# Two-branch block: windowed attention and delta-rule recurrence, gated merge, residual output

A Trainium2 kernel in Tile, and a series of changes to it. Each change is traced through the code, then its result is given.

The kernel first runs `deltanet()`, which normalises the input, splits operands into F16 high and low parts and leaves per-block results in DRAM tiles such as `hdr`, `obd` and `zad`. A second phase walks four head pairs and six blocks of 512 tokens; each call of `slot` interleaves projection matmuls, stages of up to four attention units and deferred work that `at` files under a slot number and a phase name. `TP`, `VP` and `SP` are pinned, so the instructions issued through each of them keep the order in which the code issues them. A drain loop then finishes the remaining units while `merged` multiplies the first 256-token chunk by the branch weights, and `output` forms seven block products per chunk and adds the residual. Tiles of one tag share a pool's slots, and a tile waits for a slot until the readers of an earlier holder are done.

## The inputs

The reference program's inputs, by name, type and shape:

~~~text
x_prompt: float32 [1, 1024, 1024]
x_sample: float32 [1, 2048, 1024]
norm_g: float32 [1, 1024]
w_in: float32 [1, 1024, 6160]
attn_q_norm_g: float32 [1, 64]
attn_k_norm_g: float32 [1, 64]
attn_rpb: float32 [1, 8, 15, 31]
dn_conv_w: float32 [1, 5, 1536]
dn_a_log: float32 [1, 2, 4]
dn_dt_bias: float32 [1, 2, 4]
dn_norm_g: float32 [1, 128]
w_branch_a: float32 [1, 512, 1024]
w_branch_b: float32 [1, 512, 1024]
w_out: float32 [1, 1024, 1024]
~~~

## The kernel

This version passes the check below. Parts that the changes do not touch are left out, as marked.

~~~python
from contextlib import ExitStack
import numpy as np
import concourse.bass as bass
import concourse.tile as tile
from concourse import bass_isa, mybir
F32 = mybir.dt.float32
F16 = mybir.dt.float16
BF16 = mybir.dt.bfloat16
I32 = mybir.dt.int32
AF = mybir.ActivationFunctionType
ALU = mybir.AluOpType
AX = mybir.AxisListType
PSUM = bass.MemoryType.PSUM
DRAM = bass.MemoryType.DRAM
MUL, ADD, SUB, MAX, MIN = ALU.mult, ALU.add, ALU.subtract, ALU.max, ALU.min
D = 1024
EPS = 1e-6
NEG = -1e30
SEQS = (("s", 2048), ("p", 1024))
BLK = 512
NB = 6
QA, KA, VA, ZA, QB, KB, VB, ZB, BA, GA, GB = 0, 512, 1024, 1536, 2048, 2560, 3072, 3584, 4096, 4112, 5136
# ... lines 23 to 34 left out
def emit(nc, tc, x_prompt, x_sample, norm_g, w_in, attn_q_norm_g, attn_k_norm_g, attn_rpb, dn_conv_w, dn_a_log,
         dn_dt_bias, dn_norm_g, w_branch_a, w_branch_b, w_out, cst, y_prompt, y_sample):
    class Pinned:
        def __init__(self, eng, on=False):
            self.eng, self.on, self.last, self.cost = eng, on, None, 0.0
        def pin(self, on):
            self.on, self.last = on, None
        def __getattr__(self, name):
            f = getattr(self.eng, name)
            def call(*a, **k):
# ... lines 45 to 47 left out
                elif name == "matmul":
                    n = int(np.prod(a[2].shape[1:]))
                    self.cost += n / 256 if a[2].dtype == F16 else max(0.8, n / 48)
                else:
                    self.cost += 100 + max(int(np.prod(x.shape[1:])) for x in list(a) + list(k.values()) if hasattr(x, "shape"))
                if self.on:
                    if self.last is not None:
                        tc.add_manual_dep(i.ins, self.last.ins.name,
                                          mybir.DependencyInfo(mybir.DependencyClass.NoSync, mybir.DependencyReason.DATA),
                                          reason="order")
                    self.last = i
                return i
            return call
    V, S, G, T, SY = (Pinned(e) for e in (nc.vector, nc.scalar, nc.gpsimd, nc.tensor, nc.sync))
    win = w_in[0]
    def pool(name, bufs=1, side=None, space=None):
        kw = {}
        if space is not None:
            kw["space"] = space
        if side is not None:
            kw["side"] = side
        p = tc.tile_pool(name=name, bufs=bufs, **kw)
        return p, p.__enter__()
    def close(p):
        p.__exit__(None, None, None)
    p_dr, dr = pool("dr", space=DRAM)
    p_cp, cp = pool("cp")
    ident = cp.tile([128, 128], F32, name="ident")
    SY.dma_start(ident, cst[:, 0:128])
    pg = cp.tile([128, 1], F32, name="pg")
    def pow2(m, p, s, k, V=V):
        V.tensor_scalar_max(m, m, 1e-30)
        V.tensor_scalar(p.bitcast(I32), m.bitcast(I32), 0x7F800000, None, op0=ALU.bitwise_and)
        V.tensor_scalar(s.bitcast(I32), p.bitcast(I32), -1.0, float((254 + k) << 23), op0=MUL, op1=ADD)
    def rpow(out, in_, halves, n):
        G.tensor_tensor(out, in_, halves[:, 0:1].to_broadcast([128, n]), op=ALU.pow)
    mhalf = cp.tile([128, 1], F32, name="mhalf")
    G.memset(mhalf, -0.5)
    def allmax(sm, m2, m, ps):
        n = m.shape[1]
        for a in range(0, n, ps[2]):
            c = min(ps[2], n - a)
            pm = ps[0].tile([128, ps[2], 128], F32, name="pm", tag=ps[1])
# ... lines 91 to 93 left out
    def amax(m, t):
        V.tensor_reduce(m, t.rearrange("p k c -> p (k c)"), axis=AX.X, op=MAX, apply_absolute_value=True)
    def whl(hi, lo, st, s):
        S.activation(hi, st, AF.Identity, scale=s)
        V.scalar_tensor_tensor(lo, in0=st, scalar=s, in1=hi, op0=MUL, op1=SUB)
# ... lines 99 to 103 left out
    HB = BLK // 2
    hdr = [dr.tile([128, 2, 2, 8, HB], F16, name=f"hdr{b}") for b in range(NB)]
    obd = [dr.tile([512, BLK], F32, name=f"obd{b}") for b in range(NB)]
    zad = [dr.tile([512, BLK], F32, name=f"zad{b}") for b in range(NB)]
    szd = [dr.tile([512, BLK], F32, name=f"szd{b}") for b in range(NB)]
    gtd = [dr.tile([16, 128, HB], F32, name=f"gtd{i}") for i in range(2 * NB)]
# ... lines 110 to 112 left out
    def opn(*a, **k):
        q, t = pool(*a, **k)
        stk.append(q)
        return t
    abp = cp.tile([128, 8], F32, name="abp")
    pab, po_, sab, so_ = (abp[:, i:i + 1] for i in range(4))
    wt0 = dr.tile([128, 6 * 1024], F16, name="wt0")
    ud = dr.tile([48, 120, 32], F32, name="ud")
    gg, pq, npq = (cp.tile([128, 1], F32, name=n) for n in ("gg", "pq", "npq"))
    zf = cp.tile([128, 8], F32, name="zf")
    def deltanet():
        SLOTS, UNITS, MOST, FIRST, LAST = 7, 34.0, 3000, (0, 4), (3, 5)
        sm = opn("sm", bufs=4)
        dcp = opn("dcp")
        wdp = opn("wdp", bufs=8)
        slot = opn("slot", bufs=SLOTS)
        wk = opn("wk", bufs=2)
        ps_tr = opn("ps_tr", bufs=2, space=PSUM)
# ... lines 131 to 134 left out
        TR = (ps_tr, "tr", 4)
# ... lines 136 to 138 left out
        def at(n, f, *a):
            later.setdefault(sn + n, []).append((f, a))
        def end(f, *a):
            ends_.append((f, a))
        def mid(f, *a):
            mids.append((f, a))
        def go(c, g):
            gens[c].append([sn, g])
        def advance(cs, most=None):
            for c in cs:
                for x in list(gens[c]):
                    if x[0] <= sn and (most is None or max(V.cost, S.cost) < most):
                        r = next(x[1], "end")
                        if r == "end":
                            gens[c].remove(x)
                        else:
                            x[0] = sn + (r or 1)
        def fill(u):
            while T.cost < u:
                if not next(filler, 0):
                    return
        def step_slot():
            nonlocal sn
            T.cost = V.cost = S.cost = 0.0
            for f, a in later.pop(sn, ()):
                f(*a)
            launch()
            advance("S")
            fill(0.25 * UNITS)
            advance("I")
            fill(0.5 * UNITS)
            advance("WH")
            advance("O", MOST)
            fill(0.75 * UNITS)
            for f, a in mids:
                f(*a)
            mids.clear()
            for f, a in ends_:
                f(*a)
            ends_.clear()
            advance("F")
            fill(UNITS)
            sn += 1
        class Tile:
            def __init__(self, kind, i, c, h=0):
                self.kind, self.i, self.c, self.h, self.left, self.w, self.w_, self.half = kind, i, c, h, 12, None, None, 0
        GT = [(GA, GB)[i % 2] + 128 * (i // 2) for i in range(16)]
        gtile = iter([Tile("g", i, c) for i, c in enumerate(GT)])
        OFF = (0, 0, 0, 0, 3, 5, 7, 9)
        streams = [[Tile("r", i, c + 128 * h, h) for h in range(4)] for i, c in ((1, KB), (0, QB), (2, VB))]
        streams += [[Tile("z", i, c + 128 * h, h) for h in range(4)] for i, c in enumerate((ZB, ZA))]
        streams += [[next(gtile) for _ in range(4)] for _ in range(3)]
        for s in streams[:4]:
            s.append(next(gtile))
        tiles = [t for p in range(5) for s in streams for t in s[p:p + 1]]
        NT = len(tiles)
        for n, t in enumerate(tiles):
            t.n = n
        wsc, wfc = (dcp.tile([128, NT + 5], F32, name=n) for n in ("wsc", "wfc"))
        wm2 = dcp.tile([128, NT + 20, 2], F32, name="wm2")
        WD = 1
        c1 = dcp.tile([128, 8], F32, name="c1")
        gs, fba, dng, gm, dngz = c1[:, 0:1], c1[:, 1:2], c1[:, 2:3], c1[:, 3:4], c1[:, 4:8]
        grow = slot.tile([128, D], F32, name="grow", tag="KQ")
        mask = dcp.tile([128, 2, 128], BF16, name="mask")
        mask_ = slot.tile([128, 256], F32, name="mask_", tag="IT")
        ones = dcp.tile([128, 8], F32, name="ones")
        Q64 = dcp.tile([128, 4, 64], F32, name="Q64")
# ... lines 207 to 209 left out
        cw = dcp.tile([128, 60], F32, name="cw")
        nal = dcp.tile([128, 8], F32, name="nal")
        dtb = dcp.tile([128, 8], F32, name="dtb")
        def small():
            cwr = wk.tile([60, 128], F32, name="cwr", tag="gr", bufs=1)
# ... lines 215 to 221 left out
            cw_ps = ps_tr.tile([128, 512], F32, name="cw_ps", tag="tr")
# ... lines 223 to 227 left out
        def load_x(g):
            xt = slot.tile([128, D], F32, name="xt", tag="IT")
            SY.dma_start(xt, blk_src[g // 4][128 * (g % 4):128 * (g % 4) + 128, :])
            return xt
        def rms(xt):
            jk = slot.tile([128, D], BF16, name="jk", tag="Vt")
            ss = sm.tile([128, 2], F32, name="ss")
# ... lines 235 to 240 left out
        def normalise(xt, rs):
            V.scalar_tensor_tensor(xt, in0=xt, scalar=rs, in1=grow, op0=MUL, op1=MUL)
        def transposed(xt, hh, t0):
            pts = []
            for half in range(2):
                pt = ps_sc.tile([128, 4, 128], F32, name="pt", tag="sc")
# ... lines 247 to 252 left out
        def low_part(pts, hh, hl, t0):
            for half, pt in enumerate(pts):
                ks = slice(4 * half, 4 * half + 4)
                V.tensor_tensor(hl[:, ks, t0:t0 + 128], pt, hh[:, ks, t0:t0 + 128], op=SUB)
        def half_tiles():
            return tuple(hp.tile([128, 8, HB], F16, name=n) for n in ("hh", "hl"))
        ahead = []
        def rows():
            def group(g):
                if x2:
                    xt, rs = x2.pop(0)
                else:
                    xt = load_x(g)
# ... lines 266 to 271 left out
            for g in range(2, 24):
                while len(gens["H"]) + len(ahead) + len(live) > 4:
                    yield
                go("H", group(g))
                if g > 3:
                    yield
        def rows_h():
            for n in range(1, 12):
                while n > 1 and rel.get(n - 2, sn) >= sn:
                    yield
                t = half_tiles()
                b, j = divmod(n, 2)
                for i in range(2):
                    while not ahead:
                        yield
                    g, xt = ahead.pop(0)
                    pts = transposed(xt, t[0], 128 * i)
                    end(low_part, pts, *t, 128 * i)
# ... lines 290 to 293 left out
        def cols(c, n=128):
            return win[:, c:c + n].rearrange("(k p) c -> p k c", p=128)
        def factors(a, b, ts):
            n = b - a
            m3 = sm.tile([128, 3, 8], F32, name="wma", bufs=2)
# ... lines 299 to 302 left out
            for c in range(0, n, 4):
                pm = ps_tr.tile([128, 4, 128], F32, name="pm", tag="tr")
# ... lines 305 to 321 left out
        def both(g):
            for _ in g:
                pass
        def two(t, st):
            w = wdp.tile([128, 2, 8, 128], F16, name="w")
# ... lines 327 to 331 left out
        def staged(src, k):
            n = src.shape[0] // 256
            st = wk.tile([128, n, src.shape[1]], F32, name="wst", tag="xt", bufs=2)
# ... lines 335 to 341 left out
        def split_tile(t, old, k):
# ... lines 343 to 346 left out
            if t.w_ is None:
                t.w_ = wdp.tile([128, 2, 8, 128], F16, name="w")
# ... lines 349 to 356 left out
        wba = [dcp.tile([128, 8, 16], F16, name=f"wba{i}") for i in range(2)]
        def load_first(t, tag):
            t.st = slot.tile([128, 8, 128], F32, name="wst", tag=tag)
            SY.dma_start(t.st, cols(t.c))
# ... lines 361 to 372 left out
        sb = wk.tile([128, 8, 16], F32, name="sb", tag="raw1")
# ... lines 374 to 380 left out
        def bias_table():
            gq2, gk2 = sm.tile([128, 1], F32, name="gq2", bufs=1), sm.tile([128, 1], F32, name="gk2", bufs=1)
# ... lines 383 to 385 left out
            rp = wk.tile([120, 64], F32, name="rp", tag="gr", bufs=1)
# ... lines 387 to 410 left out
        def weights(k):
            def max_(*a):
                yield from maximum(*a, k)
                maxed[k] += 1
# ... lines 415 to 446 left out
            m1 = sm.tile([128, 2], F32, name="am1", bufs=1)
            V.tensor_reduce(m1[:, 0:1], wm2[:, NT + 1:NT + 9], axis=AX.XY, op=MAX)
            V.tensor_reduce(m1[:, 1:2], wm2[:, NT + 9:NT + 17], axis=AX.XY, op=MAX)
            m3 = sm.tile([128, 3], F32, name="am4", bufs=1)
            V.tensor_reduce(m3, wm2[:, NT + 17:NT + 20], axis=AX.X, op=MAX)
            yield
            m2 = sm.tile([128, 2], F32, name="am2", bufs=1)
# ... lines 454 to 456 left out
            m2 = sm.tile([128, 3], F32, name="am3", bufs=1)
            allmax(sm, m2, m3, TR)
            s3 = sm.tile([128, 3], F32, name="as3", bufs=1)
            pow2(m2, abp[:, 4:7], s3, 14)
            for j, c in enumerate((QA, KA, VA)):
                while streams[4 + j][3].left:
                    yield
                wt = wdp.tile([128, 2, 8, 128], F16, name="w")
# ... lines 465 to 473 left out
        ba = dcp.tile([128, 8, 16], F32, name="ba")
        def halfbank():
            if not banks:
                t = ps_mm.tile([128, 2, HB], F32, name="pp", tag="mm")
# ... lines 478 to 500 left out
        def evacuate(t, n, pp):
            b, j = divmod(n, 2)
            f = wfc[:, t.n:t.n + 1]
            if t.kind == "r":
                if j == 0:
                    raws[t.h, b, t.i] = wk.tile([128, BLK + 4], F32, name=f"raw{t.i}")
# ... lines 507 to 511 left out
            th = wk.tile([128, HB], F32, name="thz", bufs=3)
# ... lines 513 to 585 left out
        def tables(u):
            be, al = ba[:, :, 0:8], ba[:, :, 8:16]
            def tl(name, bufs=3):
                return wk.tile([128, 8, 8], F32, name=name, bufs=bufs)
# ... lines 590 to 593 left out
            tmp = slot.tile([128, 8, 128], F32, name="tmp", tag="IT")
# ... lines 595 to 616 left out
            pc = ps_tr.tile([128, 2, 8, 8], F32, name="pc", tag="tr")
# ... lines 618 to 629 left out
            pr = ps_tr.tile([128, 128], F32, name="pr", tag="tr")
            T.transpose(pr[:64, :], gc.rearrange("p a b -> p (a b)"), ident)
            gr = wk.tile([64, 128], F32, name="gr", tag="gr", bufs=1)
# ... lines 633 to 636 left out
            gd = dr.tile([8, 8, 128], F32, name=f"gd{u}")
# ... lines 638 to 643 left out
            def __init__(self, raw, g, acc, tap, dst):
                self.raw, self.g, self.acc, self.tap, self.dst = raw, g, acc, tap, dst
            def rv(self, t):
                return self.raw[:, t:t + BLK].rearrange("p (c t) -> p c t", c=4)
            def w(self, t):
                return cw[:, 12 * t + self.g:12 * t + self.g + 1]
            def start(self):
                S.activation(self.acc, self.rv(0), AF.Identity, scale=self.w(0))
                S.activation(self.tap, self.rv(1), AF.Identity, scale=self.w(1))
                G.tensor_tensor(self.acc, self.acc, self.tap, op=ADD)
            def more(self, t):
                V.scalar_tensor_tensor(self.acc, in0=self.rv(t), scalar=self.w(t), in1=self.acc, op0=MUL, op1=ADD)
            def silu(self):
                th = self.rv(0)
                S.activation(th, self.acc, AF.Tanh, scale=0.5)
            def gate(self):
                V.scalar_tensor_tensor(self.dst, self.rv(0), 1.0, self.acc, ADD, MUL)
        def operands(h, b):
            o = K()
            o.KQ = slot.tile([128, 4, 2, 128], F32, name="KQ")
            o.kh = slot.tile([128, 4, 128], F32, name="kh")
            o.V = slot.tile([128, 4, 128], F32, name="Vt")
            o.P = slot.tile([128, 2, 4, 128], F32, name="P")
            o.IT = slot.tile([128, 2, 4, 128], F32, name="IT")
            o.rq = slot.tile([128, 4], F32, name="rq", bufs=8)
# ... lines 669 to 714 left out
            ptk = ps_tr.tile([128, 4, 128], F32, name="ptk", tag="tr")
            for c in range(4):
                T.transpose(ptk[:, c, :], sk[:, c, :], ident)
            nk = wk.tile([128, 4], F32, name="rqk", bufs=4)
# ... lines 719 to 722 left out
            def rsq(r, x):
                V.tensor_scalar_add(r, x, 4 * EPS)
                rpow(r, r, mhalf, 4)
# ... lines 726 to 732 left out
            pt = ps_tr.tile([128, 4, 128], F32, name="ptk2", tag="tr")
# ... lines 734 to 739 left out
            pn = ps_tr.tile([128, 4, 8], F32, name="pn", tag="tr")
            for c in range(4):
                T.matmul(pn[:, c, :], flat(rqt)[:, c, :], ones, start=True, stop=True)
            nq = wk.tile([128, 4], F32, name="rqk", bufs=4)
# ... lines 744 to 751 left out
            pt = ps_tr.tile([128, 4, 128], F32, name="ptv", tag="tr")
# ... lines 753 to 759 left out
            for c2 in range(2):
                gq = ps_tr.tile([128, 2, 2, 128], F32, name="gq", tag="tr")
# ... lines 762 to 774 left out
            if bi == 0:
                eds[h, b // 2] = dr.tile([2, 8, 4, 32, 32], F32, name=f"ed{h}{b // 2}")
# ... lines 777 to 783 left out
        def mm32(out, lhsT, rhs, r, c):
            T.matmul(out, lhsT, rhs, start=True, stop=True, tile_position=(32 * r, 32 * c))
        def inverse(h, it):
            ob = [obs[h, 2 * it], obs[h, 2 * it + 1]]
            ed = eds[h, it]
            rd = dr.tile([2, 8, 4, 32, 32], F32, name=f"rd{h}{it}")
            X = wk.tile([128, 1056], F32, name="X", bufs=1)
            U = wk.tile([128, 1024], F32, name="YT", bufs=1)
            W = wk.tile([128, 704], F32, name="Yo", bufs=1)
# ... lines 793 to 802 left out
            GD = U[:, 0:256].rearrange("p (b c i) -> p b c i", b=4, c=8)
            A16 = U[:, 256:512].rearrange("p (c i) -> p c i", c=16)
            tmp = U[:, 512:1024]
            Y = W[:, 0:512].rearrange("p (c i) -> p c i", c=16)
# ... lines 807 to 814 left out
            def mulsum(out, x, y, n):
                t = tmp[:, 0:n[0] * n[1] * n[2]].rearrange("p (a b c) -> p a b c", a=n[0], b=n[1])
                V.tensor_tensor(t, x, y, op=MUL)
                V.tensor_reduce(out, t, axis=AX.X, op=ADD)
# ... lines 819 to 858 left out
            RR = wk.tile([128, 2, 512], F32, name="RR", tag="X", bufs=1)
# ... lines 860 to 910 left out
            def level3(l, Z2):
                lv = ps_tr.tile([128, 4, 64], F32, name="lv3", tag="tr")
                for c in range(4):
                    for u in l:
                        A, B = u.A, u.B
                        T.matmul(lv[B:B + 64, c, :], u.E[A:A + 64, c, B:B + 64], Q64[A:A + 64, c, :], start=True, stop=True)
                V.tensor_copy(Z2, lv)
            def level4(l, Z2):
                lv = ps_tr.tile([128, 4, 64], F32, name="lv4", tag="tr")
                for c in range(4):
                    for u in l:
                        A, B = u.A, u.B
# ... lines 923 to 925 left out
            for l in parts:
                Z = wk.tile([128, 4, 32], F32, name="Z", bufs=1)
                lv = ps_lv.tile([128, 4, 4, 32], F32, name="lv", tag="lv")
# ... lines 929 to 933 left out
                Z2 = wk.tile([128, 4, 64], F32, name="Z2", bufs=1)
# ... lines 935 to 941 left out
        SS = {}
        def chain(h, prompt, d):
# ... lines 944 to 948 left out
            for n, (b, c) in enumerate(cs):
# ... lines 950 to 954 left out
                P, IT = o.P[:, d], o.IT[:, d]
                first_chunk, last_chunk, first_visit = n == 0, n == len(cs) - 1, d == o.d0
                while not first_visit and not o.seen[o.d0] & 1 << c:
                    yield
                M = o.P[:, o.d0, c, :]
                pk = ps_sc.tile([128, 4, 128], F32, name="pk", tag="sc")
                t = wk.tile([128, 128], F32, name="t", bufs=3)
# ... lines 962 to 970 left out
                if not last_chunk:
                    vn2 = wk.tile([128, 128], F32, name="vn2", bufs=3)
                    S.activation(vn2, pk[:, 0], AF.Identity, scale=col(tb.nbeg))
                vn = wk.tile([128, 128], F32, name="vn", bufs=3)
                S.activation(vn, pk[:, 0], AF.Identity, scale=col(tb.nbeta))
                if not first_chunk and first_visit:
                    S.activation(M, pk[:, 1], AF.Identity, scale=col(tb.egc))
                yield
# ... lines 979 to 981 left out
                if first_chunk:
                    SS[key] = wk.tile([128, 128], F32, name=f"S{int(prompt)}{d}", bufs=1)
                    V.tensor_copy(SS[key], pk[:, 2])
                elif not last_chunk:
                    V.scalar_tensor_tensor(S0, in0=S0, scalar=col(tb.egl), in1=pk[:, 2], op0=MUL, op1=ADD)
                if not first_chunk and not first_visit:
                    V.scalar_tensor_tensor(M, in0=pk[:, 1], scalar=col(tb.egc), in1=M, op0=MUL, op1=ADD)
                if first_chunk and first_visit:
                    V.tensor_copy(M, pk[:, 3])
                else:
# ... lines 992 to 997 left out
        def finish(o):
            M = o.P[:, o.d0]
            ss = sm.tile([128, 4], F32, name="ssf", bufs=2)
# ... lines 1001 to 1004 left out
            a = sm.tile([128, 4], F32, name="af", bufs=4)
# ... lines 1006 to 1014 left out
            pt = ps_tr.tile([128, 4, 128], F32, name="ptf", tag="tr")
# ... lines 1016 to 1026 left out
        def launch():
            l = todo["half"]
            if l and rel.get(l[0] - 2, sn) < sn:
                n = l.pop(0)
                t = half_tiles()
                for i in range(2):
                    SY.dma_start(t[i], hdr[n % 12 // 2][:, i, n % 2])
                at(2, halves.__setitem__, n, t)
            l = todo["op"]
            if l and len(live) < SLOTS and len(gens["H"]) + len(ahead) + len(live) < 6 + (len(rel) > 11) and opstage[0] and nraw.get(l[0], 0) == (6 if l[0][1] in LAST else 9) and \
                    len(tabs) > l[0][1] // 2:
                opstage[0] = 0
                live.add(l[0])
                go("O", operands(*l.pop(0)))
            l = todo["inv"]
            if l and not invbusy[0] and opdone.get((l[0][0], 2 * l[0][1] + 1), sn) < sn:
                invbusy[0] = True
                go("I", inverse(*l.pop(0)))
            l = todo["sc"]
            if n_bias and len(rel) > 24:
                go("W", bias_table())
                n_bias.clear()
            if l and chains[0] < 3 and (l[0][0], 2 if l[0][1] else l[0][2]) in invdone:
                chains[0] += 1
                go("S", chain(*l.pop(0)))
        for e in (T, V, S, G, SY):
            e.pin(True)
# ... lines 1054 to 1068 left out
        f = factors(0, 1, pt0[:1])
        next(f)
        next(f)
        normalise(xs[1], rs[1])
        both(f)
# ... lines 1074 to 1077 left out
        sg = small()
        next(sg)
        amax(wm2[:, 1, 0:1], pt0[1].st)
        both(factors(1, 2, pt0[1:2]))
# ... lines 1082 to 1086 left out
        filler = products()
        prologue.clear()
        def rest():
            for t in pt0[2:4]:
# ... lines 1091 to 1096 left out
            yield from beta_weights()
            next(sg, 0)
            yield
            for t in pt0[4:]:
# ... lines 1101 to 1105 left out
        go("W", weights(1))
        while 59 not in rel or any(todo.values()) or any(gens.values()) or later:
            step_slot()
        for e in (T, V, S, G, SY):
            e.pin(False)
        while stk:
            close(stk.pop())
    deltanet()
    oad = [dr.tile([512, BLK], F32, name=f"oad{b}") for b in range(NB)]
    TB = 256
    PIN, LA, SBB, PHB, SQB, QSB, OTB = 7, 2, 4, 2, 3, 2, 1
    PW = [3, 4, 4, 3, 3, 7]
    PT = [3, 4, 4, 3, 3, 7]
    BTB = 3
    XB = 3
    XS = [5, 9, 13]
# ... lines 1122 to 1129 left out
    NPS = [2, 2, 2, 1]
# ... lines 1131 to 1135 left out
    def bias_tile(h, rt):
        nr = 16 if rt == 1 else 12
        bt = wk.tile([128, 3, nr * 32], F32, name="bt", tag="bt", bufs=BTB)
# ... lines 1139 to 1153 left out
    def pair(hp_):
        w = K()
        w.hp, w.rt, w.q, w.k, w.sq = hp_, None, {}, {}, []
        w.hi, w.lo = (nw.tile([128, 3, 8, 128], F16, name=f"w{n}", tag=f"w{n}") for n in ("hi", "lo"))
        w.vd = dr.tile([48, 64, 256], F16, name=f"vd{hp_}")
        w.p = [None] * 3
        return w
    def pair_scales(w, V):
        fs = []
        for j in range(3):
            fs.append(sm.tile([128, 1], F32, name=f"fn{j}", bufs=2))
            V.tensor_scalar(fs[j], w.p[j], pg, 2.0 ** -3, op0=MUL, op1=MUL)
        w.frow = sm.tile([128, 2, 4], F32, name="frow", bufs=2)
# ... lines 1167 to 1169 left out
        w.fo = sm.tile([128, 1], F32, name="fo", bufs=3)
        V.tensor_tensor(w.fo, fs[2], zf[:, 4 + w.hp:5 + w.hp], op=MUL)
    def load_weights(n, src, hi, lo, done, s=None):
        def load():
            st = ne.tile([128, src.shape[0] // 128, src.shape[1]], F32, name="wst", tag="xt", bufs=XB)
            with tc.issue_after(anchors["last"].ins):
                SY.dma_start(st, src.rearrange("(k p) c -> p k c", p=128))
            if s is None:
                at(1, "dve", biggest, st)
            else:
                at(1, "act", high, st, s)
        def biggest(st):
            m = sm.tile([128, 1], F32, name="wm")
            VP.tensor_reduce(m, st.rearrange("p k c -> p (k c)"), axis=AX.X, op=MAX, apply_absolute_value=True)
            at(0, "pe", spread, st, m)
        def spread(st, m):
            pm = ps_Q.tile([128, 128], F32, name="pm", tag="Q")
            TP.transpose(pm, m.to_broadcast([128, 128]), ident)
            at(0, "dve2", scale, st, pm)
        def scale(st, pm):
            m2 = sm.tile([128, 1], F32, name="wm2")
            VP.tensor_reduce(m2, pm, axis=AX.X, op=MAX)
            ps = sm.tile([128, 2], F32, name="wps", bufs=8)
# ... lines 1193 to 1195 left out
        def high(st, s):
            SP.activation(hi, st, AF.Identity, scale=s)
            at(0, "dve2", low, st, s)
        def low(st, s):
            VP.scalar_tensor_tensor(lo, in0=st, scalar=s, in1=hi, op0=MUL, op1=SUB)
        at(n, "dma", load)
    def next_pair(w):
        def done(j):
            def f(p):
                w.p[j] = p
                if j == 2:
                    pair_scales(w, VP)
            return f
        for j, c in enumerate((QA, KA, VA)):
            load_weights(XS[j], win[:, c + 128 * w.hp:c + 128 * w.hp + 128], w.hi[:, j], w.lo[:, j], done(j))
    TP, VP, SP = Pinned(T, PIN & 1), Pinned(V, PIN & 2), Pinned(S, PIN & 4)
    def proj_mm(w, b, t):
        hh, hl = H[b]
        ts = slice(128 * t, 128 * t + 128)
        pp = ps_mm.tile([128, 384], F32, name="ppn", tag="mm")
        for k in range(8):
            TP.matmul(pp, hh[:, k, ts], w.hi[:, :, k, :], start=(k == 0), stop=False)
            yield
            TP.matmul(pp, hh[:, k, ts], w.lo[:, :, k, :], start=False, stop=False)
            yield
            TP.matmul(pp, hl[:, k, ts], w.hi[:, :, k, :], start=False, stop=(k == 7))
            yield
        at(0, "act", proj_parts, w, b, t, pp)
    def proj_parts(w, b, t, pp):
        qs = ne.tile([128, 384], F32, name="qs", bufs=QSB)
        SP.activation(qs, pp, AF.Copy, scale=2.0 ** -20)
        sq = ne.tile([128, 4, 64], F32, name="sqn", bufs=SQB)
        SP.activation(sq.rearrange("p a b -> p (a b)"), qs[:, 0:256], AF.Square)
        vt = ne.tile([128, 2, 128], F16, name="vt")
        SP.activation(vt[:, 0], qs[:, 256:384], AF.Copy)
        G.tensor_tensor(vt[:, 1], qs[:, 256:384], vt[:, 0], op=SUB)
        def norm():
            ss = sm.tile([128, 4], F32, name="ssn")
# ... lines 1234 to 1241 left out
        def scale(ss):
# ... lines 1243 to 1245 left out
            if t % 2:
                at(1, "pe", proj_tr, w, b, t // 2)
        at(0, "dve1", norm)
    def proj_tr(w, b, t2):
        pt = ps_Q.tile([128, 2, 256], F32, name="pqk", tag="Q")
        for j in range(2):
            x = w.sq.pop(0)
            TP.transpose(pt[:, 0].rearrange("p (b r c) -> p r b c", b=4, r=4)[:, 2 * j:2 * j + 2], x[:, 0:128], ident)
            TP.transpose(pt[:, 1, 128 * j:128 * j + 128], x[:, 128:256], ident)
        if t2 == 0:
            w.q[b] = tuple(nk.tile([128, BLK], F16, name=n, bufs=5) for n in ("qh", "ql"))
        sq = 0 if b < 4 else 1
        if sq not in w.k:
            w.k[sq] = tuple(nk.tile([128, (2048, 1024)[sq]], F16, name=f"{n}{sq}", bufs=(1, 2)[sq]) for n in ("kh", "kl"))
        qh, ql = w.q[b]
        kh, kl = w.k[sq]
        qv = lambda t: t.rearrange("p (b r) -> p b r", b=4)[:, :, 64 * t2:64 * t2 + 64]
        pq_ = pt[:, 0].rearrange("p (b r) -> p b r", b=4)
        bs = slice(BLK * (b - 4 * sq) + 256 * t2, BLK * (b - 4 * sq) + 256 * t2 + 256)
        def high():
            SP.activation(qv(qh), pq_, AF.Identity, scale=gg)
            SP.activation(kh[:, bs], pt[:, 1], AF.Copy)
# ... lines 1268 to 1272 left out
        at(0, "act2", high)
        at(0, "dve2", low)
    types = (0, 1, 1, 2, 0, 2)
    def unit_bias(u):
        if u.w.rt != types[u.b]:
            u.w.rt = types[u.b]
            u.w.bts = [bias_tile(2 * u.w.hp + hd, u.w.rt) for hd in range(2)]
    def unit_scores(u):
# ... lines 1281 to 1285 left out
        if cb == 0:
            w.Os = wk.tile([128, 4, 128], F32, name="Os")
# ... lines 1288 to 1290 left out
        pS = [ps_S.tile([128, 512], F32, name="pS", tag="S") for _ in range(2)]
# ... lines 1292 to 1296 left out
        u.Sb = [wk.tile([128, 512], F32, name="Sb", bufs=SBB) for _ in range(2)]
        mx = sm.tile([128, 2], F32, name="mx")
# ... lines 1299 to 1301 left out
        u.nm = sm.tile([128, 2], F32, name="nm")
        VP.tensor_tensor(u.nm, mx, npq.to_broadcast([128, 2]), op=MUL)
    def unit_exp(u):
        N = 32 * u.nr
        u.sme = sm.tile([128, 2], F32, name="sme", bufs=4)
# ... lines 1307 to 1309 left out
    def unit_transpose(u, hd):
        w, N = u.w, 32 * u.nr
        if hd == 0:
            u.vw = wk.tile([128, 4, 256], F16, name="vw")
            for j in range(u.nr // 4):
                SY.dma_start(u.vw[:, j, :], w.vd[u.kr + 4 * j:u.kr + 4 * j + 4, u.kc:u.kc + 32, :])
            u.ph = [wk.tile([128, 512], F16, name="ph", bufs=PHB) for _ in range(2)]
            u.pl = [wk.tile([128, 512], F16, name="pl", bufs=PHB) for _ in range(2)]
            u.pT = [None, None]
        u.pT[hd] = pT = ps_T.tile([128, 512], F32, name="pT", tag="T")
# ... lines 1320 to 1322 left out
    def unit_low(u, hd):
        N = 32 * u.nr
        VP.tensor_tensor(u.pl[hd][:, 0:N], u.pT[hd][:, 0:N], u.ph[hd][:, 0:N], op=SUB)
        if hd:
            u.rs = sm.tile([128, 2], F32, name="rsn")
            VP.reciprocal(u.rs, u.sme)
    def unit_values(u):
        u.po = po = ps_O.tile([128, 2, 2, 64], F32, name="pon", tag="o")
# ... lines 1331 to 1337 left out
    def unit_out(u):
        os = u.Os[:, u.cb].rearrange("p (h e) -> p h e", h=2)
        for hd in range(2):
            SP.activation(os[:, hd], u.po[:, hd, 1], AF.Identity, scale=u.rs[:, hd:hd + 1])
    def unit_sum(u):
        os = u.Os[:, u.cb].rearrange("p (h e) -> p h e", h=2)
        for hd in range(2):
            VP.scalar_tensor_tensor(os[:, hd], in0=u.po[:, hd, 0], scalar=u.rs[:, hd:hd + 1], in1=os[:, hd], op0=MUL, op1=ADD)
    def block_out(u):
        pO = ps_Q.tile([128, BLK], F32, name="pO", tag="Q")
        for cb in range(4):
            TP.transpose(pO.rearrange("p (r c) -> p r c", c=64)[:, :, 16 * cb:16 * cb + 16], u.Os[:, cb], ident)
        dst = lambda d: d[u.b][128 * u.w.hp:128 * u.w.hp + 128, :]
        ot = wk.tile([128, BLK], F32, name="otn", bufs=OTB)
        SY.dma_start(ot, dst(zad))
        def gate():
            VP.scalar_tensor_tensor(ot, in0=pO, scalar=u.w.fo, in1=ot, op0=MUL, op1=MUL)
            SY.dma_start(dst(oad), ot)
        at(0, "dve2", gate)
    def branch_weights(n):
        for e in range(8):
            if e % 2 == 0:
                y = h1.tile([128, 2, 2, 2, 4, 128], F16, name=f"y{e}", tag="h", bufs=4)
                for i in range(2):
                    for j in range(2):
                        wy[e + i, j] = y[:, i, j, 0], y[:, i, j, 1]
            for j in range(2):
                load_weights(n + (2 * e + j) * 2 // 3, (w_branch_a, w_branch_b)[j][0][:, 128 * e:128 * e + 128], *wy[e, j], None, sab)
    wy = {}
    H = [None] * NB
    for b in (4, 5, 0, 1, 2, 3):
        H[b] = [(h1 if b > 3 else hr).tile([128, 8, BLK], F16, name=f"r{n}{b}", tag="h", bufs=4 if b > 3 else 8)
                for n in "hl"]
    def load_H(b):
        for j in range(2):
            for i in range(2):
                SY.dma_start(H[b][i][:, :, HB * j:HB * j + HB], hdr[b][:, i, j])
    w = pair(0)
    for i, t in enumerate((w.hi, w.lo)):
        SY.dma_start(t.rearrange("p j k c -> p (j k c)"), wt0[:, 3072 * i:3072 * i + 3072])
    w.p = [abp[:, 4 + j:5 + j] for j in range(3)]
    pair_scales(w, V)
    load_H(4)
    load_H(5)
    order = [8, 9, 0, 1, 2, 3, 4, 5, 6, 7, 10, 11]
    L11, L12, L22, S1, S2, S3, S4 = range(7)
    R11, R21, R22, T1, T3, T4, T2 = range(7)
    def chunk(i):
        c = K()
        c.i, cs = i, slice(TB * (i % 2), TB * (i % 2) + TB)
        c.pp = pcn.tile([128, 1], F32, name="opp", bufs=4)
        def big(name, *shape):
            return hr.tile([128, *shape], F16 if name == "op" else F32, name=name, tag="h", bufs=8)
        def steps():
# ... lines 1392 to 1401 left out
            m, m2, s = (pcn.tile([128, 1], F32, name=n, bufs=2) for n in ("om", "om2", "osp"))
            VP.tensor_reduce(m, x.rearrange("p a k t -> p (a k t)"), axis=AX.X, op=MAX, apply_absolute_value=True)
            yield
            pm = ps_Q.tile([128, 128], F32, name="pm", tag="Q")
# ... lines 1406 to 1417 left out
    def parts(hi, lo, src, s):
        SP.activation(hi, src, AF.Identity, scale=s)
        VP.scalar_tensor_tensor(lo, in0=src, scalar=s, in1=hi, op0=MUL, op1=SUB)
    def merged(c, m):
        c.m = []
        for p in range(4):
            th = c.th[p // 2][:, 2 * (p % 2):2 * (p % 2) + 2]
            for e in range(2):
                y = ps_g.tile([128, 2, TB], F32, name="py_", tag="g")
                for j in range(2):
                    (wh, wl), (oh, ol) = wy[2 * p + e, j], c.o[j]
                    for k in range(4):
                        TP.matmul(y[:, j], wh[:, k], oh[:, k], start=(k == 0), stop=False)
                        yield
                        TP.matmul(y[:, j], wh[:, k], ol[:, k], start=False, stop=False)
                        yield
                        TP.matmul(y[:, j], wl[:, k], oh[:, k], start=False, stop=(k == 3))
                        yield
                posts.append((gated, th[:, e], y))
            posts.append((blocks, c, m, p, th[:, :, 0], th[:, :, 1]))
    posts, due, splits = [], [], []
    def gated(th, y):
        VP.scalar_tensor_tensor(th, in0=th, scalar=1.0, in1=y, op0=ADD, op1=MUL)
    def blocks(c, m, p, u, v):
        G.tensor_tensor(u, u, v, op=ADD)
        l, q = (x.rearrange("p a (b t) -> p a b t", b=2) for x in (u, v))
        G.tensor_tensor(q[:, 0, 0], l[:, 0, 1], l[:, 1, 1], op=ADD)
        G.tensor_tensor(q[:, 1, 0], l[:, 0, 0], l[:, 0, 1], op=SUB)
        G.tensor_tensor(q[:, 0, 1], q[:, 0, 0], l[:, 0, 0], op=SUB)
        G.tensor_tensor(q[:, 1, 1], l[:, 1, 0], q[:, 0, 1], op=SUB)
        splits.append((c, m, p, l, q))
    def post():
        for f, *x in due:
            f(*x)
        due[:] = posts
        posts.clear()
    def split():
        while splits:
            c, m, p, l, q = splits.pop(0)
            t = m(p)
            c.m.append((t[:, 0], t[:, 1]))
            for d, x in ((slice(0, 2), l[:, :, 0]), (slice(2, 3), l[:, 1:2, 1]), (slice(3, 7), q)):
                x_ = t[:, :, d] if len(x.shape) == 3 else t[:, :, d].rearrange("p i (a b) t -> p i a b t", a=2)
                parts(x_[:, 0], x_[:, 1], x, 2.0 ** -28)
    def output(c):
        i = c.i
        xs, ys, t0 = (x_sample[0], y_sample[0], TB * i) if i < 8 else (x_prompt[0], y_prompt[0], TB * (i - 8))
        rows = [slice(t0 + 128 * t, t0 + 128 * t + 128) for t in range(2)]
        fo = pcn.tile([128, 1], F32, name="ofo", bufs=2)
        VP.tensor_tensor(fo, c.pp, fab, op=MUL)
        xt = [ws.tile([128, 2, 512], F32, name="xo", tag="st", bufs=4) for t in range(2)]
        for t in range(2):
            SY.dma_start(xt[t].rearrange("p a b -> p (a b)"), xs[rows[t], :])
        def product(l, r):
            ps = ps_o.tile([128, 512], F32, name="po_", tag="o")
            for p in range(4):
                (mh, ml), (wh, wl) = c.m[p], wo[p]
                TP.matmul(ps, mh[:, l], wh[:, r], start=p == 0, stop=False)
                TP.matmul(ps, mh[:, l], wl[:, r], start=False, stop=False)
                TP.matmul(ps, ml[:, l], wh[:, r], start=False, stop=p == 3)
            return ps
        def plus(x, ps):
            VP.scalar_tensor_tensor(x, in0=ps, scalar=fo, in1=x, op0=MUL, op1=ADD)
        def add(x, u):
            G.tensor_tensor(x, x, u, op=ADD)
        x11, x12, x21, x22 = (xt[t][:, n] for t in range(2) for n in range(2))
        u = ws.tile([128, 2, 512], F32, name="u", tag="st", bufs=4)[:, 0]
        SP.activation(u, product(L11, R11), AF.Identity, scale=fo)
        add(x11, u)
        yield
        plus(u, product(S2, T2))
        add(x12, u)
        yield
        plus(u, product(S3, T3))
        add(x22, u)
        add(x21, u)
        yield
        ps = product(S1, T1)
        plus(x12, ps)
        plus(x22, ps)
        yield
        plus(x11, product(L12, R21))
        yield
        plus(x12, product(S4, R22))
        SY.dma_start(ys[rows[0], :], xt[0].rearrange("p a b -> p (a b)"))
        yield
        plus(x21, product(L22, T4))
        SY.dma_start(ys[rows[1], :], xt[1].rearrange("p a b -> p (a b)"))
        yield
    def early():
        nonlocal ws, p_ws
        close(p_ne)
        p_ws, ws = pool("ws", side="right")
        sts.extend(load_out(i) for i in range(4))
    def load_out(i):
        p, n = divmod(i, 2)
        st = ws.tile([128, 4, 256], F32, name="wst", tag="st", bufs=4)
# ... lines 1515 to 1521 left out
    def at(n, eng, f, *a):
        later.setdefault((sn + n, eng), []).append((f, a))
    def run(eng):
        for f, a in later.pop((sn, eng), ()):
            f(*a)
    def work(n, mm):
        for _ in range(n):
            next(mm, None)
    def slot(mm):
        nonlocal sn
        run("dma")
        if units and units[0][0] <= sn:
            unit_bias(units[0][1])
        work(PW[0], mm)
        out = None
        if C:
            out = C.pop(0)
            unit_values(out)
            unit_out(out)
        work(PW[1], mm)
        run("act")
        run("dve")
        t = B.pop(0)[1] if B and B[0][0] <= sn else None
        if out:
            unit_sum(out)
        for hd in range(2):
            if t:
                unit_transpose(t, hd)
                unit_low(t, hd)
            work(PW[2 + hd], mm)
        if t:
            C.append(t)
        run("dve1")
        post()
        for u in E:
            unit_exp(u)
        E.clear()
        if out and out.cb == 3:
            block_out(out)
        run("pe")
        work(PW[4], mm)
        if units and units[0][0] <= sn:
            u = units.pop(0)[1]
            unit_scores(u)
            E.append(u)
            B.append((sn + 2, u))
        run("act2")
        run("dve2")
        post()
        split()
        work(PW[5], mm)
        sn += 1
    cs_ = []
    nwm = lambda p: nw.tile([128, 2, 7, 128], F16, name="mm", tag=("whi", "wlo")[p % 2], bufs=2)
    wkm = lambda p: wk.tile([128, 2, 7, 128], F16, name="mm", bufs=4)
    def begin(i, ns):
        cs_.append(chunk(i))
        def load():
            with tc.issue_after(anchors["last"].ins):
                next(cs_[-1].steps)
        for n, e, f in zip(ns, ("dma", "dve", "pe", "dve2", "dve2"), (load, *[next] * 4)):
            at(n, e, f, *() if f is load else (cs_[-1].steps,))
    for hp_ in range(4):
        if hp_:
            w = nxt
        if hp_ < 3:
            nxt = pair(hp_ + 1)
            next_pair(nxt)
        for b, ats in ((4, ()), (5, (4,)), (0, ()), (1, (0,)), (2, (1,)), (3, (2, 3, 5))):
            if hp_ == 3 and b == 0:
                branch_weights(0)
            for t in range(4):
                if hp_ == 3 and b == 3 and t == 2:
                    begin(order[0], (0, 4, 4, 4, 5))
                mm = proj_mm(w, b, t)
                slot(mm)
                work(1, mm)
            if hp_ == 0 and b in (4, 5, 0, 1):
                with tc.issue_after(anchors[b].ins):
                    load_H((2, 3, None, None, 0, 1)[b])
# ... lines 1602 to 1608 left out
    begin(order[1], (1, 6, 6, 6, 7))
    filler = iter(())
    n = 0
    PW = PT
    while units or B or C or later:
        if ws is None and done == 48:
            early()
        n += 1
        if n == 6:
            filler = merged(cs_[0], nwm)
        slot(filler)
    while stk:
        close(stk.pop())
    pw = opn("pw")
    wk = opn("pwk", bufs=2)
    sm = opn("psm", bufs=4)
    ps_o = opn("p_o", bufs=5, space=PSUM)
    fab = sm.tile([128, 1], F32, name="fab", bufs=1)
    VP.tensor_tensor(fab, pab, po_, op=MUL)
    VP.tensor_scalar_mul(fab, fab, 2.0 ** (-1 + 28 + 2 - 42))
    so4 = sm.tile([128, 1], F32, name="so4", bufs=1)
    VP.tensor_scalar_mul(so4, so_, 0.25)
    wo = [[pw.tile([128, 7, 512], F16, name=f"wo{n}{p}") for n in "hl"] for p in range(4)]
    def out_weights():
        old = None
        for i in range(8):
            st = sts[i]
            hi, lo = (w[:, :, 256 * (i % 2):256 * (i % 2) + 256] for w in wo[i // 2])
            parts(hi[:, 0:3], lo[:, 0:3], st[:, 1:4], so4)
            G.tensor_tensor(st[:, 0], st[:, 0], st[:, 1], op=SUB)
            G.tensor_tensor(st[:, 3], st[:, 3], st[:, 0], op=SUB)
            G.tensor_tensor(st[:, 2], st[:, 2], st[:, 3], op=SUB)
            G.tensor_tensor(st[:, 1], st[:, 3], st[:, 1], op=SUB)
            if old:
                parts(*old, so4)
                if len(sts) < 8:
                    sts.append(load_out(len(sts)))
            old = hi[:, 3:7], lo[:, 3:7], st
            yield
        parts(*old, so4)
        yield
    def run_merged(g, other=iter(())):
        for n, _ in enumerate(g, 1):
            if n % 24 == 0:
                post()
                next(other, None)
            if n % 48 == 36:
                split()
    ow = out_weights()
    run_merged(filler, ow)
    for n in range(12):
# ... lines 1660 to 1663 left out
        if n < 10:
            cs_.append(chunk(order[n + 2]))
        ps = cs_[n + 2].steps if n < 10 else iter(())
        for k, _ in enumerate(output(cs_[n])):
            post()
            if k == 1:
                split()
            if k in (0, 1, 3, 4, 5):
                next(ps, None)
    for p in (p_g, p_Q, p_ws, p_hr, p_h1, p_nw, p_pc):
        close(p)
    while stk:
        close(stk.pop())
    close(p_cp)
    close(p_dr)
_INS = ["x_prompt", "x_sample", "norm_g", "w_in", "attn_q_norm_g", "attn_k_norm_g", "attn_rpb", "dn_conv_w", "dn_a_log",
        "dn_dt_bias", "dn_norm_g", "w_branch_a", "w_branch_b", "w_out"]
_OUTS = [("y_prompt", (1, 1024, 1024)), ("y_sample", (1, 2048, 1024))]
def kernel(**inputs):
# ... lines 1683 to 1687 left out
    aps = {n[3:]: nc.dram_tensor(n, a.shape, mybir.dt.from_np(a.dtype), kind="ExternalInput").ap()
           for n, a in arrays.items()}
    for n, shape in _OUTS:
        aps[n] = nc.dram_tensor(f"out_{n}", shape, F32, kind="ExternalOutput").ap()
# ... lines 1692 to 1696 left out
~~~

## The check

Each version is built for the chip and then run in the instruction-level simulator with its race detector on. The run must end, and the outputs must be finite and agree with the reference within bounds. A version can fail by a data race (a PSUM bank conflict among them), a semaphore race, a deadlock, NaN or inf, wrong values, a read of memory that it has not written, or a refusal by the build. The simulator fills memory that was never written with NaN and refuses most reads of bytes that still belong to an earlier tile. Tile gives a tile its slot at its first write; tiles of one tag take their slots in the order in which the code first writes them, while other ready work may be reordered; a deadlock over slots is found when the kernel is built.

## Change 1, to the kernel above

~~~diff
--- before.py
+++ after.py
@@ -1579,7 +1579,7 @@
         def load():
             with tc.issue_after(anchors["last"].ins):
                 next(cs_[-1].steps)
-        for n, e, f in zip(ns, ("dma", "dve", "pe", "dve2", "dve2"), (load, *[next] * 4)):
+        for n, e, f in zip(ns, ("dma", "dve2", "pe", "dve2", "dve2"), (load, *[next] * 4)):
             at(n, e, f, *() if f is load else (cs_[-1].steps,))
     for hp_ in range(4):
         if hp_:
~~~

The change moves the second resumption of each chunk's `steps` generator in `begin` from the "dve" phase of its slot to "dve2", after "pe". Two things are to be checked: whether the resumptions still run every step in its written order, and whether `pm` can obtain a slot of tag "Q" in `ps_Q` without waiting on `VP` work pinned behind its own reader.

`at` files each resumption under `(sn + n, eng)`, `slot` calls `run("pe")` before `run("dve2")`, and all five entries call `next` on one generator. Counted from the last pair's start, the first `begin` runs at slot 22: the load is in 22, slot 26 resumes once in "pe" and twice in "dve2", and slot 27 once. The second `begin` gives 25, three in 30, and 31. `VP.tensor_reduce(m, ...)` still precedes `pm`, and all five steps run in written order.

One unit starts per slot, block 0 in 18 to 21, block 1 in 22 to 25, block 2 in 26 to 29. Each leaves `C` three slots after its scores, so `block_out` writes `pO` in 24, 28 and 32, with `gate` in the same slot's "dve2". The last `proj_tr` and its `low` are in 25. Neither `pO` nor `pqk` falls in 26 or 30, so every `VP` reader of an earlier "Q" tile is pinned ahead of `pm`'s reader. The next "Q" tile comes after 27 and after 31, so no wait closes.

Verdict: it passes the check.

Result: the version passed the check.

## Change 2, on top of change 1

~~~diff
--- before.py
+++ after.py
@@ -1115,7 +1115,7 @@
     TB = 256
     PIN, LA, SBB, PHB, SQB, QSB, OTB = 7, 2, 4, 2, 3, 2, 1
     PW = [3, 4, 4, 3, 3, 7]
-    PT = [3, 4, 4, 3, 3, 7]
+    PT = [2, 3, 3, 2, 2, 4]
     BTB = 3
     XB = 3
     XS = [5, 9, 13]
@@ -1435,7 +1435,7 @@
                         yield
                 posts.append((gated, th[:, e], y))
             posts.append((blocks, c, m, p, th[:, :, 0], th[:, :, 1]))
-    posts, due, splits = [], [], []
+    posts, splits = [], []
     def gated(th, y):
         VP.scalar_tensor_tensor(th, in0=th, scalar=1.0, in1=y, op0=ADD, op1=MUL)
     def blocks(c, m, p, u, v):
@@ -1447,10 +1447,9 @@
         G.tensor_tensor(q[:, 1, 1], l[:, 1, 0], q[:, 0, 1], op=SUB)
         splits.append((c, m, p, l, q))
     def post():
-        for f, *x in due:
+        while len(posts) > 1:
+            f, *x = posts.pop(0)
             f(*x)
-        due[:] = posts
-        posts.clear()
     def split():
         while splits:
             c, m, p, l, q = splits.pop(0)
@@ -1590,9 +1589,9 @@
         for b, ats in ((4, ()), (5, (4,)), (0, ()), (1, (0,)), (2, (1,)), (3, (2, 3, 5))):
             if hp_ == 3 and b == 0:
                 branch_weights(0)
+            if hp_ == 3 and b == 3:
+                begin(order[0], (0, 2, 3, 3, 4))
             for t in range(4):
-                if hp_ == 3 and b == 3 and t == 2:
-                    begin(order[0], (0, 4, 4, 4, 5))
                 mm = proj_mm(w, b, t)
                 slot(mm)
                 work(1, mm)
@@ -1606,7 +1605,7 @@
                     units.append((sn + LA, u))
     close(p_mm)
     p_g, ps_g = pool("p_g", bufs=2, side="right", space=PSUM)
-    begin(order[1], (1, 6, 6, 6, 7))
+    begin(order[1], (1, 3, 4, 4, 5))
     filler = iter(())
     n = 0
     PW = PT
@@ -1614,7 +1613,7 @@
         if ws is None and done == 48:
             early()
         n += 1
-        if n == 6:
+        if n == 2:
             filler = merged(cs_[0], nwm)
         slot(filler)
     while stk:
@@ -1667,6 +1666,8 @@
         for k, _ in enumerate(output(cs_[n])):
             post()
             if k == 1:
+                posts.append((lambda: None,))
+                post()
                 split()
             if k in (0, 1, 3, 4, 5):
                 next(ps, None)
~~~

The change lowers `PT`, replaces the `due` stage with a `posts` queue that keeps its last entry, starts chunk 0 and `merged` earlier, shortens both chunks' delays, and adds an empty entry before a `split()`. Two things are to be checked: whether `c.th` and `c.o` are complete when `merged` first uses them, and whether each `gated` call frees its `py_` slot in `ps_g` without a cyclic wait.

Slots are counted from the last pair's start. Chunk 0 begins at 20, so its five resumptions fall in 20, 22, 23, 23 and 24, while `n == 2` is slot 25. Every step is issued by then. However, block 4's last unit leaves `C` in 20, and its `gate` stores to `oad[4]` in "dve2" of that slot, behind the load in "dma", so `c.o` would take rows not yet written. That fault would show only when the kernel runs.

Each `py_` takes 24 matmuls and `ps_g` has two slots. `post()` now holds back a lone `gated`. In slot 28 the third tile's matmul waits for it, while `unit_sum`, pinned ahead of that `gated`, waits for `unit_values` behind the matmul. This circle is real, but `TP` stops five slots earlier.

Beside the seven banks in `NPS = [2, 2, 2, 1]`, PSUM's eight leave "Q" one slot. In "pe" of slot 23 the chunk's `pm`, registered at 20, precedes `proj_tr` for `t == 1`, whose `pqk` needs that slot. `pm`'s reader is in "dve2", on `VP` behind `u.nm` of `unit_scores`. `u.nm` needs scores that `TP` issues behind the `pqk` transposes. So `pqk` waits for `pm`, `pm` for `u.nm`, and `u.nm` for `pqk`.

Verdict: it deadlocks.

Result: the version deadlocked.

~~~text
DeadlockException: Deadlock detected!
Tile otn_33332 (needed by I-33333, InstDMACopy from kernel.py::45) is waiting for a slot of tag 'otn' (without tag= or offset=, a tile's tag is its name) of pool 'nwk' (bufs=1); all of that tag's slots are held by otn_32953.
Tile bt_33470 (needed by I-33471, InstMemset from kernel.py::45) is waiting for a slot of tag 'bt' (without tag= or offset=, a tile's tag is its name) of pool 'nwk' (bufs=3); all of that tag's slots are held by bt_32645, bt_32655, bt_33460.
Tile vw_33012 (needed by I-33013, InstDMACopy from kernel.py::45) is waiting for a slot of tag 'vw' (without tag= or offset=, a tile's tag is its name) of pool 'nwk' (bufs=2); all of that tag's slots are held by vw_32799, vw_32912.
[cut]
~~~

## Change 3, to the kernel above

~~~diff
--- before.py
+++ after.py
@@ -1614,7 +1614,7 @@
         if ws is None and done == 48:
             early()
         n += 1
-        if n == 6:
+        if n == 2:
             filler = merged(cs_[0], nwm)
         slot(filler)
     while stk:
~~~

The change makes `merged(cs_[0], nwm)` the filler on the second pass of the drain loop instead of the sixth. Two things are to be checked: whether the scheduled resumptions of `cs_[0].steps` have set and filled `c.th` and `c.o` before `merged` first reads them, and whether the `py_` tiles obtain their `ps_g` slots without blocking the remaining attention units.

Slots are counted from the last pair's start. `begin(order[0], (0, 4, 4, 4, 5))` runs at 22: the load resumes `steps` in slot 22, three resumptions follow in 26 and one in 27. The drain loop's first pass is slot 24, so `n == 2` hands `merged` to slot 25. There `work(PW[0], mm)` issues three matmuls, the first reading `oh[:, k]` from `c.o[0]`, an F16 "op" tile. Its scale `s` is only allocated in the second resumption and follows from `pm` in the third, both in slot 26. No write of the tile stands before the read.

Each `py_` takes 24 matmuls, one slot's worth. Its `gated` entry passes through `due` and runs at the second `post()` of the next slot, before a third tile is requested, so two `ps_g` slots suffice and no unit is blocked.

A tile holds a slot only from its first write. The matmul therefore reads bytes of tag "h" that still belong to an `H` tile, and the simulator refuses the read. A chip would multiply stale projection input.

Verdict: it reads memory that it has not written, or goes out of bounds.

Result: the version read memory that it had not written, or went out of bounds.

~~~text
RuntimeError: Attempt to read data for sbuf tensor op_32638 (id: 3200) accessed memory that's potentially conflicting with
  - rl3_23102 (line 1369, 
~~~

## Change 4, to the kernel above

~~~diff
--- before.py
+++ after.py
@@ -1590,9 +1590,9 @@
         for b, ats in ((4, ()), (5, (4,)), (0, ()), (1, (0,)), (2, (1,)), (3, (2, 3, 5))):
             if hp_ == 3 and b == 0:
                 branch_weights(0)
+            if hp_ == 3 and b == 3:
+                begin(order[0], (0, 2, 2, 2, 3))
             for t in range(4):
-                if hp_ == 3 and b == 3 and t == 2:
-                    begin(order[0], (0, 4, 4, 4, 5))
                 mm = proj_mm(w, b, t)
                 slot(mm)
                 work(1, mm)
~~~

The change calls `begin(order[0], ...)` before the last projection block's first slot instead of its third, with shorter delays for the later steps. Two things are to be checked: whether the chunk's tiles of tag "h" in `hr` take only slots whose `H` readers can finish first, and whether `pm` gets a "Q" slot in `ps_Q` without a cyclic wait against `pO` and `pqk`.

Slots are counted from the last pair's start. `begin` now runs at 20, and its resumptions fall in 20, 22, 22, 22 and 23. `hr` gives tag "h" eight slots, two for each of `H[0]` to `H[3]`. `proj_mm` reads the first six tiles for the last time in slots 8 to 19. `H[3]` is read until 23, on `TP` behind the chunk's transpose into `pm` in 22, so this place holds if the chunk writes at most six such tiles before `pm`; the lines that write them are left out.

`pm` is written and read in slot 22. `block_out` writes `pO` in 20 and 24, and `proj_tr` writes `pqk` in 21 and 23. No circle closes on "Q".

The load decides. `order[0]` is 8, the first 256 tokens of block 4, whose attention half lies in `oad[4]`. The previous pair's twelve units for blocks 2, 3 and 5 start from slot 2, one per slot, so block 4's four start in 14 to 17. The last leaves `C` in 20, and its `gate` stores rows 384 to 511 in "dve2" of slot 20. The load stands in "dma" of that slot, ahead of the store, and takes those 128 rows unwritten, as NaN.

Verdict: it produces NaN or inf.

Result: the version produced NaN or inf.

~~~text
NonfiniteError: oad4_23050 has 32768 nan elements, 25%
~~~
